# A change to a kernel

A Trainium2 kernel in Tile for eight cores. Each change is traced through the code before it is run; then its result is given, and at the end why.

## The reference

~~~python
import jax, jax.numpy as jnp
from jax import lax
import numpy as np
D_MODEL = 1024
BATCH = 1
SEQ = 512
DEPTH = 1
DEC_BATCH = 1
DEC_SEQ = 1024
PAST_LEN = 128
N_FOURIER_GROUPS = 4
FOURIER_GROUP_DIM = 128
FOURIER_WIDTH = N_FOURIER_GROUPS * FOURIER_GROUP_DIM
N_RET_HEADS = 8
RET_QK_DIM = 64
RET_V_DIM = 128
RET_QK_WIDTH = N_RET_HEADS * RET_QK_DIM
RET_V_WIDTH = N_RET_HEADS * RET_V_DIM
CHUNK = 128
ROPE_THETA = 10000.0
D_FF = 2816
CONV_WIDTH = 3
NORM_EPS = 1e-6
GN_EPS = 1e-5
IN_SPLITS = [FOURIER_WIDTH, RET_QK_WIDTH, RET_QK_WIDTH, RET_V_WIDTH, RET_V_WIDTH, D_MODEL, D_MODEL]
IN_WIDTH = sum(IN_SPLITS)
kernel_name = "hybrid_fnet_retention_convglu_encoder"
def rms_norm(x, g):
    xf = x.astype(jnp.float32)
    y = xf * lax.rsqrt(jnp.mean(xf * xf, axis=-1, keepdims=True) + NORM_EPS)
    return (y * g.astype(jnp.float32)).astype(x.dtype)
def rotary(x):
    s, d = x.shape[1], x.shape[-1]
    inv = ROPE_THETA ** (-jnp.arange(0, d, 2, dtype=jnp.float32) / d)
    ang = jnp.arange(s, dtype=jnp.float32)[:, None] * inv[None, :]
    cos = jnp.cos(ang)[None, :, None, :]
    sin = jnp.sin(ang)[None, :, None, :]
    xf = x.astype(jnp.float32)
    x1, x2 = xf[..., : d // 2], xf[..., d // 2:]
    return jnp.concatenate([x1 * cos - x2 * sin, x1 * sin + x2 * cos], axis=-1)
def fourier_mix(f):
    b, s, _ = f.shape
    fg = f.reshape(b, s, N_FOURIER_GROUPS, FOURIER_GROUP_DIM).astype(jnp.float32)
    y = jnp.fft.fft2(fg, axes=(1, 3), norm="ortho").real
    return y.reshape(b, s, FOURIER_WIDTH).astype(f.dtype)
def retention_direction(q, k, v, log_gamma, include_diag):
    b, s, h, dk = q.shape
    dv = v.shape[-1]
    n_chunks = s // CHUNK
    def chunks(t):
        return t.reshape(b, n_chunks, CHUNK, h, t.shape[-1]).transpose(1, 0, 3, 2, 4)
    qc, kc, vc = chunks(q), chunks(k), chunks(v)
    pos = jnp.arange(CHUNK, dtype=jnp.float32)
    diff = pos[:, None] - pos[None, :]
    mask = (diff >= 0) if include_diag else (diff > 0)
    inner_decay = jnp.where(mask[None], jnp.exp(log_gamma[:, None, None] * jnp.maximum(diff, 0.0)[None]), 0.0)
    q_decay = jnp.exp(log_gamma[:, None] * (pos + 1.0)[None])[..., None]
    k_decay = jnp.exp(log_gamma[:, None] * (CHUNK - 1.0 - pos)[None])[..., None]
    chunk_decay = jnp.exp(log_gamma * CHUNK)[:, None, None]
    def step(state, inp):
        qi, ki, vi = inp
        scores = jnp.einsum('bhqd,bhkd->bhqk', qi, ki) * inner_decay
        o = jnp.einsum('bhqk,bhke->bhqe', scores, vi) + jnp.einsum('bhqd,bhde->bhqe', qi * q_decay, state)
        state = chunk_decay * state + jnp.einsum('bhkd,bhke->bhde', ki * k_decay, vi)
        return state, o
    s0 = jnp.zeros((b, h, dk, dv), jnp.float32)
    _, o = lax.scan(step, s0, (qc, kc, vc))
    return o.transpose(1, 0, 3, 2, 4).reshape(b, s, h, dv)
def bidirectional_retention(q, k, v, g, decay_logit):
    b, s = q.shape[0], q.shape[1]
    log_gamma = jax.nn.log_sigmoid(decay_logit.astype(jnp.float32))
    qr = rotary(q) * (RET_QK_DIM ** -0.5)
    kr = rotary(k)
    vf = v.reshape(b, s, N_RET_HEADS, RET_V_DIM).astype(jnp.float32)
    o_fwd = retention_direction(qr, kr, vf, log_gamma[0], True)
    o_bwd = retention_direction(qr[:, ::-1], kr[:, ::-1], vf[:, ::-1], log_gamma[1], False)[:, ::-1]
    o = o_fwd + o_bwd
    mu = jnp.mean(o, axis=-1, keepdims=True)
    var = jnp.mean(jnp.square(o - mu), axis=-1, keepdims=True)
    o = (o - mu) * lax.rsqrt(var + GN_EPS)
    return o.reshape(b, s, RET_V_WIDTH).astype(v.dtype) * jax.nn.silu(g)
def encoder_layer(x, norm1_g, w_in, w_four_proj, w_ret_proj, w_out, ret_decay_logit,
                  norm2_g, w_up, conv_w, conv_b, w_down):
    b, s, _ = x.shape
    u = rms_norm(x, norm1_g)
    proj = u @ w_in
    f, q, k, v, g_ret, g_a, g_b = jnp.split(proj, list(np.cumsum(IN_SPLITS[:-1])), axis=-1)
    branch_a = fourier_mix(f) @ w_four_proj
    q = q.reshape(b, s, N_RET_HEADS, RET_QK_DIM)
    k = k.reshape(b, s, N_RET_HEADS, RET_QK_DIM)
    branch_b = bidirectional_retention(q, k, v, g_ret, ret_decay_logit) @ w_ret_proj
    merged = jax.nn.sigmoid(g_a) * branch_a + jax.nn.sigmoid(g_b) * branch_b
    x = x + merged @ w_out
    u2 = rms_norm(x, norm2_g)
    h_gate, h_val = jnp.split(u2 @ w_up, 2, axis=-1)
    hp = jnp.pad(h_gate, ((0, 0), (1, 1), (0, 0)))
    h_conv = hp[:, :-2] * conv_w[0] + hp[:, 1:-1] * conv_w[1] + hp[:, 2:] * conv_w[2] + conv_b
    x = x + (jax.nn.gelu(h_conv, approximate=False) * h_val) @ w_down
    return x
def setup_float32(seed: int = 0) -> dict:
    key = jax.random.key(0)
    ks = jax.random.split(key, 16)
    f32 = jnp.float32
    gamma0 = 1.0 - 2.0 ** (-5.0 - np.arange(N_RET_HEADS, dtype=np.float32))
    logit0 = jnp.asarray(np.log(gamma0 / (1.0 - gamma0)).astype(np.float32))
    decay_logit = logit0[None, None, :] + 0.05 * jax.random.normal(ks[7], (DEPTH, 2, N_RET_HEADS), f32)
    return {
        "x_prompt": jax.random.normal(ks[0], (BATCH, SEQ, D_MODEL), f32),
        "x_sample": jax.random.normal(ks[1], (DEC_BATCH, DEC_SEQ, D_MODEL), f32),
        "norm1_g": 1.0 + 0.02 * jax.random.normal(ks[2], (DEPTH, D_MODEL), f32),
        "w_in": jax.random.normal(ks[3], (DEPTH, D_MODEL, IN_WIDTH), f32) * D_MODEL ** -0.5,
        "w_four_proj": jax.random.normal(ks[4], (DEPTH, FOURIER_WIDTH, D_MODEL), f32) * FOURIER_WIDTH ** -0.5,
        "w_ret_proj": jax.random.normal(ks[5], (DEPTH, RET_V_WIDTH, D_MODEL), f32) * RET_V_WIDTH ** -0.5,
        "w_out": jax.random.normal(ks[6], (DEPTH, D_MODEL, D_MODEL), f32) * D_MODEL ** -0.5,
        "ret_decay_logit": decay_logit,
        "norm2_g": 1.0 + 0.02 * jax.random.normal(ks[8], (DEPTH, D_MODEL), f32),
        "w_up": jax.random.normal(ks[9], (DEPTH, D_MODEL, 2 * D_FF), f32) * D_MODEL ** -0.5,
        "conv_w": jax.random.normal(ks[10], (DEPTH, CONV_WIDTH, D_FF), f32) * CONV_WIDTH ** -0.5,
        "conv_b": 0.01 * jax.random.normal(ks[11], (DEPTH, D_FF), f32),
        "w_down": jax.random.normal(ks[12], (DEPTH, D_FF, D_MODEL), f32) * D_FF ** -0.5,
        "final_norm_g": 1.0 + 0.02 * jax.random.normal(ks[13], (D_MODEL,), f32),
    }
def reference_float32(x_prompt, x_sample, norm1_g, w_in, w_four_proj, w_ret_proj, w_out, ret_decay_logit,
              norm2_g, w_up, conv_w, conv_b, w_down, final_norm_g):
    def trunk(x):
        for l in range(DEPTH):
            x = encoder_layer(x, norm1_g[l], w_in[l], w_four_proj[l], w_ret_proj[l], w_out[l],
                              ret_decay_logit[l], norm2_g[l], w_up[l], conv_w[l], conv_b[l], w_down[l])
        return rms_norm(x, final_norm_g)
    y_prompt = trunk(x_prompt)
    y_sample = trunk(x_sample)
    return (y_prompt, y_sample)
_drawn_inputs = setup_float32
def setup_float32(seed=0):
    import zlib
    import numpy as np
    out = dict(_drawn_inputs(seed))
    spreads = {}
    factors = {'norm1_g': 3.409, 'norm2_g': 4.077, 'conv_b': 23.395, 'final_norm_g': 7.509}
    for name, (base, spread) in spreads.items():
        noise = np.random.default_rng([zlib.crc32(name.encode()), seed]).standard_normal(out[name].shape)
        drawn = base * np.exp(spread * noise) if base else spread * noise
        out[name] = __import__('jax').numpy.asarray(drawn.astype(out[name].dtype))
    for name, factor in factors.items():
        out[name] = (out[name] * factor).astype(out[name].dtype)
    return out
def setup_inputs():
    return {k: jnp.asarray(v).astype(jnp.bfloat16) for k, v in setup_float32(0).items()}
def reference(**inputs):
    out = reference_float32(**{k: v.astype(jnp.float32) for k, v in inputs.items()})
    return jax.tree.map(lambda v: v.astype(jnp.bfloat16), out)
~~~

## The kernel

This version passes the check below. Parts that the changes do not touch are left out, as marked.

~~~python
import math
import ml_dtypes
import numpy as np
import concourse.bass as bass
import concourse.tile as tile
from concourse import mybir
from concourse.libnrt import (
    PhysicalAddress,
    get_dma_mask_from_physical,
    logical_to_physical_core_id,
)
BF = mybir.dt.bfloat16
F32 = mybir.dt.float32
I32 = mybir.dt.int32
AF = mybir.ActivationFunctionType
OP = mybir.AluOpType
AX = mybir.AxisListType
NCOL = 1542
PB = 2
SB = 516
XN = 1584
XPB = 16
XSB = 544
def input_shard_spec():
    return {"ret_decay_logit": (None, None, ("core_a", "core_b", "hbm"))}
def _tables():
    t = {}
    inv = 10000.0 ** (-np.arange(0, 64, 2, dtype=np.float64) / 64)
    ang = np.arange(1024)[:, None] * inv[None, :]
    c, s = np.cos(ang), np.sin(ang)
    rope = np.concatenate([c, -s, s], axis=1)
    t["rope"] = rope.reshape(8, 128, 96).transpose(1, 0, 2).astype(ml_dtypes.bfloat16)
    a = 2 * np.pi * ((np.arange(256)[:, None] * np.arange(512)[None, :]) % 512) / 512
    tab = np.stack([np.cos(a), -np.sin(a)], 0).reshape(2, 2, 128, 512)
    t["fs"] = tab.transpose(2, 0, 1, 3).astype(ml_dtypes.bfloat16)
    p1 = 2 * np.pi * np.arange(512) / 1024
    p2 = 2 * np.pi * np.arange(256) / 512
    tw = np.concatenate(
        [np.cos(p1).reshape(4, 128), np.cos(p2).reshape(2, 128), np.sin(p1).reshape(4, 128), np.sin(p2).reshape(2, 128)], 0
    )
    t["tw"] = tw.T.astype(np.float32)
    a = 2 * np.pi * ((np.arange(128)[:, None] * np.arange(128)[None, :]) % 128) / 128
    cc, ss = np.cos(a) / math.sqrt(128), np.sin(a) / math.sqrt(128)
    t["ch"] = np.concatenate(
        [cc[:, 64:65], cc[:, 0:32], 0 * ss[:, 64:65], ss[:, 0:32], cc[:, 32:33], cc[:, 32:64], -ss[:, 32:33], ss[:, 32:64]], 1
    ).astype(ml_dtypes.bfloat16)
    j = np.arange(128)[:, None].astype(np.float64)
    i = np.arange(128)[None, :].astype(np.float64)
    eq = np.where(j < 64, i + 1, 128 - i)
    pos = np.concatenate([eq, np.maximum(i - j, 0), np.maximum(j - i, 0), 127 - j, j, t.pop("tw")], 1)
    t["pos"] = pos.astype(np.float32)
    t["pair4"] = (np.equal.outer(np.arange(128) % 32, np.arange(128) % 32) / 1024).astype(np.float32)
    t["pair"] = (np.equal.outer(np.arange(128) % 64, np.arange(128) % 64) / 1024).astype(np.float32)
    mk = np.zeros((128, 2, 2, 66))
    mk[np.arange(65), 0, 0, np.arange(1, 66)] = 1
    mk[127, 0, 1, 0] = 1
    mk[np.arange(63, 128), 1, 0, np.arange(65)] = 1
    mk[0, 1, 1, 65] = 1
    t["mk"] = mk.reshape(128, 264).astype(ml_dtypes.bfloat16)
    t["id"] = np.eye(128).astype(ml_dtypes.bfloat16)
    return t
def _a2a_masks(src_phys, dst_phys):
    taken = 0
    out = {}
    order = sorted(range(8), key=lambda r: bin(get_dma_mask_from_physical(src_phys, dst_phys[r])).count("1"))
    for r in order:
        free = get_dma_mask_from_physical(src_phys, dst_phys[r]) & ~taken
        es = [e for e in range(16) if free >> e & 1][:2]
        assert len(es) == 2
        m = sum(1 << e for e in es)
        taken |= m
        out[r] = m
    return out
def kernel(tc: tile.TileContext, ins: dict, outs: list) -> None:
    nc = tc.nc
    tabs = {k: nc.inline_tensor(v, name="tab_" + k) for k, v in _tables().items()}
    x_p, x_s = ins["x_prompt"], ins["x_sample"]
    w_in = ins["w_in"]
# ... lines 79 to 81 left out
    ):
        A1, A2, BB, CC = 0, 49920, 49920 + 90112, 49920 + 90112 + 49152
        cnt = [0]
        def at(off, shape, dt, name):
            return big.tile(shape, dt, name=name, offset=off)
        class Bump:
            def __init__(self, off, end):
                self.off, self.end = off, end
            def __call__(self, shape, dt, name):
                n = int(np.prod(shape[1:])) * mybir.dt.size(dt)
                n = (n + 31) // 32 * 32
                t = at(self.off, shape, dt, name)
                self.off += n
                assert self.off <= self.end, (name, self.off, self.end)
                return t
        def mm():
            cnt[0] += 1
            return ps.tile([128, 512], F32, name=f"mm{cnt[0]}", tag="mm", bufs=8)
        def tr():
            return mm()[:].bitcast(BF).rearrange("p (a b) -> p a b", b=128)
# ... lines 102 to 108 left out
        ta = c([128, 8, 196], BF, "ta")
        tb = c([128, 8, 196], BF, "tb")
        yrecv = c([128, 4, 196], BF, "yrecv")
        rrecv = c([128, 8, 196], BF, "rrecv")
# ... lines 113 to 128 left out
        wv = a([128, 8, 128], BF, "wv")
        qq = at(o_raw, [128, 12, 128], BF, "qq")
        zk = at(o_raw + 3072, [128, 12, 64], BF, "zk")
        o_t = a.off
        wfT = a([128, 8, 128], BF, "wfT")
        vrows = a([128, 128], BF, "vrows")
        vrows1 = a([128, 128], BF, "vrows1")
        chn = a([128, 66], BF, "chn")
        mk = a([128, 132], BF, "mk")
        kf0 = a([128, 12, 128], BF, "kf0")
        kb0 = a([128, 12, 128], BF, "kb0")
        wall = a([128, 8, 322], BF, "wall")
        fsT = a([128, 2, 2, 512], BF, "fsT")
        lhsC = a([128, 6, 128], BF, "lhsC")
        lhsS = a([128, 6, 128], BF, "lhsS")
        lc2 = a([128, 6, 128], BF, "lc2")
        ls2 = a([128, 6, 128], BF, "ls2")
        ftm = a([128, 3, 4, 66], BF, "ftm")
        rope = a([128, 8, 96], BF, "rope")
        rtmp = [a([128, 4, 128], BF, f"rtmp{i}") for i in range(4)]
        pos = a([128, 398], F32, "pos")
        tw = pos[:, 386:398]
        rob = a([128, 196], BF, "rob")
        dtm = a([128, 128], F32, "dtm")
        qdec = a([128, 128], BF, "qdec")
        dmat = a([128, 128], BF, "dmat")
        proj = a([128, 12, 322], BF, "proj")
        qkT = a([128, 3, 8, 128], BF, "qkT")
        qfbT = a([128, 12, 128], BF, "qfbT")
        sT = a([128, 12, 128], BF, "sT")
        S = a([128, 12, 128], F32, "S")
        Sb = a([128, 12, 128], BF, "Sb")
        o_osq = a.off
        osq = [a([128, 4, 128], BF, f"osq{i}") for i in range(2)]
        rtok = [a([128, 4, 128], BF, f"rtok{i}") for i in range(2)]
        ybuf = a([64, NCOL], BF, "ybuf")
        o_rbuf = a.off
        rbuf = a([128, NCOL], BF, "rbuf")
        wg = [at(BB + 8192 * i, [128, 8, 512], BF, f"wg{i}") for i in range(6)]
        wfour = at(A1 + 25344, [128, 4, 1024], BF, "wfour")
        wret = at(A1 + 25344 + 8192, [128, 8, 1024], BF, "wret")
        wout = at(A1, [128, 8, 1024], BF, "wout")
        sc = nc.scalar
        sy = nc.sync
        ve = nc.vector
        gp = nc.gpsimd
# ... lines 175 to 177 left out
        ve.memset(wz[:], 0.0)
        gp.dma_start(out=ident[:], in_=tabs["id"][:, :])
        gp.dma_start(out=vrows1[0:8, :], in_=ins["norm1_g"][0].rearrange("(k p) -> k p", p=128))
        gp.dma_start(out=lgb[:], in_=ins["ret_decay_logit"][0].rearrange("a b -> b a").to_broadcast([128, 2]))
        sy.dma_start_transpose(out=xT[:, :, XSB : XSB + 128], in_=x_s[0, 0:128, :])
        gp.memset(nexp[:], math.e)
        gp.memset(S[:, 0, :], 0.0)
# ... lines 185 to 196 left out
        def xload(i, n=2):
            src = x_s[0, 128 * i : 128 * (i + n), :] if i < 8 else x_p[0, 128 * (i - 8) : 128 * (i - 8 + n), :]
            sy.dma_start_transpose(out=xT[:, :, xoff[i] : xoff[i] + 128 * n], in_=src)
        pa_ = sc.partition_id()
        sc.dma_start(out=wqk[:, :, 0:64], in_=w_k[:, :, bass.ds(pa_ * 64 + 512, 64)])
        sc.dma_start(out=wqk[:, :, 64:128], in_=w_k[:, :, bass.ds(pa_ * 64 + 1024, 64)])
        sc.dma_start(out=wv[:], in_=w_k[:, :, bass.ds(pa_ * 128 + 1536, 128)])
        ps_ = sy.partition_id()
        sy.dma_start(out=chn[:], in_=tabs["ch"][:, bass.ds((ps_ % 2) * 66, 66)])
        xload(1, 1)
        sy.dma_start_transpose(
            out=wfT[:].rearrange("p k d -> p (k d)").unsqueeze(1), in_=w_in[0][:, bass.ds((ps_ // 2) * 128, 128)]
        )
        pid = ve.partition_id()
        xload(2, 1)
        xload(3, 1)
        sy.dma_start(out=pos[:], in_=tabs["pos"][:, :])
        xload(4)
        xload(6)
        sy.dma_start(out=rope[:], in_=tabs["rope"][:, :, :])
        xload(8)
        xload(10)
        sy.dma_start(out=mk[:], in_=tabs["mk"][:, bass.ds((ps_ % 2) * 132, 132)])
        def load_wg(i, eng=sy):
            c0 = 2560 + (512 * i + 1024) % 3072
            eng.dma_start(out=wg[i][:], in_=w_k[:, :, c0 : c0 + 512])
        load_wg(0)
        sy.dma_start(out=fsT[:], in_=tabs["fs"][:, :, :, :])
        load_wg(1)
        sy.dma_start(out=vrows[8:16, :], in_=ins["norm2_g"][0].rearrange("(k p) -> k p", p=128))
        sy.dma_start(out=vrows[16:82, :], in_=ins["conv_w"][0].flatten().rearrange("(k p) -> k p", p=128))
        sy.dma_start(out=vrows[82:104, :], in_=ins["conv_b"][0].rearrange("(k p) -> k p", p=128))
        load_wg(2)
        def load_k(w, nm, eng=sy, k0=0, k1=8):
            src = ins[nm][0].rearrange("(k p) n -> p k n", p=128)
            for k in range(k0, k1, 2):
                eng.dma_start(out=w[:, k : k + 2, :], in_=src[:, k : k + 2, :])
        def load_late():
            for i in (3, 4, 5):
                load_wg(i)
            src = ins["w_four_proj"][0].rearrange("(g c) n -> c g n", c=128)
            for p0, r0, n in ((0, 64, 1), (1, 0, 32), (33, 97, 31), (64, 96, 1), (65, 32, 32), (97, 65, 31)):
                sy.dma_start(out=wfour[p0 : p0 + n, :, :], in_=src[r0 : r0 + n, :, :])
            load_k(wret, "w_ret_proj", k1=2)
        def rsq(y, v, eps, eng=ve):
            n = y.shape[-1]
            eng.tensor_scalar(out=y, in0=v, scalar1=eps, scalar2=None, op0=OP.add)
            gp.tensor_tensor(out=y, in0=y, in1=nhalf[0 : y.shape[0], 0:n], op=OP.pow)
        g1 = vecs[:, 104:112]
        g2 = vecs[:, 8:16]
        lgx = small[:, 0:2]
        lab = small[:, 2:4]
        labs = small[:, 12:14]
        lg = small[:, 4:6]
        lgq = small[:, 6:7]
        kd = small[:, 7:9]
        g128 = small[:, 9:10]
        ln8 = vecs[:, 112:113]
        ve.memset(ln8, -math.log(8.0))
        def decay():
            ve.scalar_tensor_tensor(out=labs, in0=lgb[:], scalar=-1.0, in1=lgb[:], op0=OP.mult, op1=OP.min)
            ve.tensor_scalar(out=lgx, in0=lgb[:], scalar1=0.0, scalar2=None, op0=OP.min)
            gp.tensor_tensor(out=lab, in0=nexp[:], in1=labs, op=OP.pow)
            sc.activation(out=lab, in_=lab, func=AF.Ln, bias=1.0)
            gp.tensor_tensor(out=lg, in0=lgx, in1=lab, op=OP.subtract)
            gp.tensor_copy(out=lgq[0:64], in_=lg[0:64, 0:1])
            gp.tensor_copy(out=lgq[64:128], in_=lg[64:128, 1:2])
        def decay_tables():
            sc.activation(out=g128, in_=lgq, func=AF.Exp, scale=128.0)
            sc.activation(out=qdec[:], in_=pos[:, 0:128], func=AF.Exp, scale=lgq, bias=ln8)
            ve.tensor_scalar(out=dtm[:], in0=pos[:, 128:256], scalar1=lg[:, 0:1], scalar2=None, op0=OP.mult)
            ve.scalar_tensor_tensor(
                out=dtm[:], in0=pos[:, 256:384], scalar=lg[:, 1:2], in1=dtm[:], op0=OP.mult, op1=OP.add
            )
            sc.activation(out=dmat[:], in_=dtm[:], func=AF.Exp, bias=ln8)
            sc.activation(out=kd[:, 0:1], in_=pos[:, 384:385], func=AF.Exp, scale=lg[:, 0:1])
            sc.activation(out=kd[:, 1:2], in_=pos[:, 385:386], func=AF.Exp, scale=lg[:, 1:2])
        wps = mm()
        def warm(n):
            for _ in range(n):
                pe.matmul(wps[:], lhsT=ones[:], rhs=wz[:], start=True, stop=True)
        vmean = small[:, 16:24]
        wsc = at(o_osq + 1024, [128, 128], BF, "wsc")
        def wall_prep():
            vp = tr()
            pe.transpose(vp[:, 0, 0:8], vrows1[0:8, :], ident[0:8, 0:8])
            ve.tensor_copy(out=g1, in_=vp[:, 0, 0:8])
            gp.tensor_tensor(
                out=wall[:, 4:6, 66:194], in0=wqk[:, 4:6, :], in1=g1[:, 4:6].unsqueeze(2).to_broadcast([128, 2, 128]), op=OP.mult
            )
            for k in range(4):
                ve.tensor_scalar(out=wall[:, k, 66:194], in0=wqk[:, k, :], scalar1=g1[:, k : k + 1], scalar2=None, op0=OP.mult)
            for k in range(6, 8):
                sc.activation(out=wall[:, k, 66:194], in_=wqk[:, k, :], func=AF.Copy, scale=g1[:, k : k + 1])
        def wall_v():
            for k in range(5, 8):
                sc.activation(out=wsc[:], in_=wv[:, k, :], func=AF.Copy, accum_out=vmean[:, k : k + 1])
            ve.tensor_reduce(out=vmean[:, 0:5], in_=wv[:, 0:5, :], axis=AX.X, op=OP.add)
            ve.scalar_tensor_tensor(
                out=vmean[:, 0:5], in0=vmean[:, 0:5], scalar=-1.0 / 128, in1=g1[:, 0:5], op0=OP.mult, op1=OP.mult
            )
            for k in range(5):
                ve.tensor_scalar(
                    out=wall[:, k, 194:322], in0=wv[:, k, :], scalar1=g1[:, k : k + 1], scalar2=vmean[:, k : k + 1],
                    op0=OP.mult, op1=OP.add,
                )
                if k == 0:
                    ve.scalar_tensor_tensor(
                        out=vmean[:, 5:8], in0=vmean[:, 5:8], scalar=-1.0 / 128, in1=g1[:, 5:8], op0=OP.mult, op1=OP.mult
                    )
            for k in range(5, 8):
                sc.activation(
                    out=wall[:, k, 194:322], in_=wv[:, k, :], func=AF.Identity, scale=g1[:, k : k + 1], bias=vmean[:, k : k + 1]
                )
        def wall_f():
            wms = []
            for half in range(2):
                wm = mm()
                for k in range(4):
                    pe.matmul(wm[:, 66 * k : 66 * (k + 1)], lhsT=wfT[:, 4 * half + k, :], rhs=chn[:], start=True, stop=True)
                wms.append(wm)
            for half in range(2):
                ve.tensor_tensor(
                    out=wall[:, 4 * half : 4 * half + 4, 0:66],
                    in0=wms[half][:, 0:264].rearrange("p (k n) -> p k n", k=4),
                    in1=g1[:, 4 * half : 4 * half + 4].unsqueeze(2).to_broadcast([128, 4, 66]),
                    op=OP.mult,
                )
        def vecs_prep():
            vp = tr()
            pe.transpose(vp[:, 0, :], vrows[:], ident[:])
            ve.tensor_copy(out=vecs[:, 0:104], in_=vp[:, 0, 0:104])
# ... lines 329 to 333 left out
        def sqa(j, eng):
            o = xoff[2 * j]
            xs = xT[:, :, o : o + 256]
            if eng is sc:
                sc.activation(out=sq8[j % 3][:], in_=xs, func=AF.Square)
            else:
                eng.tensor_tensor(out=sq8[j % 3][:], in0=xs, in1=xs, op=OP.mult)
        def sqh(*js):
            for j in js:
                ve.tensor_tensor(out=sq4[j % 2][:], in0=sq8[j % 3][:, 0:4, :], in1=sq8[j % 3][:, 4:8, :], op=OP.add)
            for j in js:
                ve.tensor_tensor(out=sq2[j % 2][:], in0=sq4[j % 2][:, 0:2, :], in1=sq4[j % 2][:, 2:4, :], op=OP.add)
            for j in js:
                o = xoff[2 * j]
                ve.tensor_tensor(out=sqsum[:, o : o + 256], in0=sq2[j % 2][:, 0, :], in1=sq2[j % 2][:, 1, :], op=OP.add)
        def rst_mm(lo):
            q = mm()
            for t in range(lo, lo + 4):
                pe.matmul(q[:, t - lo : t - lo + 1], lhsT=sqsum[:, xoff[t] : xoff[t] + 128], rhs=mcol[:], start=True, stop=True)
            y = small[:, rcol[lo] : rcol[lo] + 4]
            ve.tensor_scalar(out=y, in0=q[:, 0:4], scalar1=1e-6, scalar2=None, op0=OP.add)
        def rst_pow(lo):
            y = small[:, rcol[lo] : rcol[lo] + 4]
            gp.tensor_tensor(out=y, in0=y, in1=nhalf[:], op=OP.pow)
        def rst(lo):
            rst_mm(lo)
            rst_pow(lo)
        pps = {}
        def pmm(t, ks=range(8), c0=0, c1=322):
            if t not in pps:
                pps[t] = mm()
            p = pps[t]
            for k in ks:
                pe.matmul(
                    p[:, c0:c1], lhsT=xT[:, k, xoff[t] : xoff[t] + 128], rhs=wall[:, k, c0:c1], start=k == 0, stop=k == 7
                )
        def pev(t):
            sc.activation(out=proj[:, t, :], in_=pps[t][:, 0:322], func=AF.Copy, scale=small[:, rcol[t] : rcol[t] + 1])
        rcnt = [0]
        def ropes(t0, c0):
# ... lines 374 to 377 left out
            def half(h):
                return lambda: ve.tensor_tensor(
                    out=b4[:, :, h::2, :], in0=src[:, :, 1 - h :: 2, :],
                    in1=rope[:, c0 : c0 + 4, 32 + 32 * h : 64 + 32 * h].unsqueeze(2).to_broadcast([128, 4, 2, 32]), op=OP.mult,
                )
            def add(o, lo, en):
                return lambda: en.tensor_tensor(out=o, in0=a_[:, :, lo : lo + 64], in1=b_[:, :, lo : lo + 64], op=OP.add)
            return [
                lambda: ve.tensor_tensor(
# ... lines 387 to 390 left out
                half(1),
                add(zk[:, t0 : t0 + 4, :], 64, ve),
                add(qq[:, t0 : t0 + 4, 0:64], 0, ve),
                add(qq[:, t0 : t0 + 4, 64:128], 0, gp),
            ]
        def run(fs):
            for f_ in fs:
                f_()
        def kfb(t0, en, which=None):
            for d in (0, 1) if which is None else (which,):
                o = (kf0, kb0)[d][:, t0 : t0 + 4, 64 * d : 64 * d + 64]
                en.tensor_scalar(out=o, in0=zk[:, t0 : t0 + 4, :], scalar1=kd[:, d : d + 1], scalar2=None, op0=OP.mult)
        def ret_tp(t0):
            p = tr()
            for i in range(4):
                pe.transpose(p[:, i, :], qq[:, t0 + i, :], ident[:])
            for i in range(2):
                pe.transpose(p[:, 4 + i, :], zk[:, t0 + 2 * i : t0 + 2 * i + 2, :].rearrange("p a b -> p (a b)"), ident[:])
            g = t0 // 4
            sc.activation(out=qkT[:, g, 0:6, :], in_=p[:, 0:6, :], func=AF.Copy)
        def ret_qfb(t0):
            ve.tensor_tensor(
                out=qfbT[:, t0 : t0 + 4, :], in0=qkT[:, t0 // 4, 0:4, :],
                in1=qdec[:].unsqueeze(1).to_broadcast([128, 4, 128]), op=OP.mult,
            )
# ... lines 416 to 430 left out
        def ret_kv(t0, n):
            kvs = kv_ps[t0] = []
            for g in range(n // 4):
                p = mm()
                for i in range(4):
                    t, u = t0 + 4 * g + i, t0 + n - 1 - (4 * g + i)
                    if 4 * g + i == n - 1:
                        break
                    sl = p[:, 128 * i : 128 * (i + 1)]
                    pe.matmul(sl[0:64], lhsT=kf0[:, t, 0:64], rhs=proj[:, t, 194:322], start=True, stop=True)
                    pe.matmul(sl[64:128], lhsT=kb0[:, u, 64:128], rhs=proj[:, u, 194:322], start=True, stop=True)
                kvs.append(p)
        def ret_state(t0, i):
            ve.scalar_tensor_tensor(
                out=S[:, t0 + i + 1, :], in0=S[:, t0 + i, :], scalar=g128,
                in1=kv_ps[t0][i // 4][:, 128 * (i % 4) : 128 * (i % 4 + 1)], op0=OP.mult, op1=OP.add,
            )
        def ret_sb(t0, n):
            ve.tensor_copy(out=Sb[0:64, t0 : t0 + n, :], in_=S[0:64, t0 : t0 + n, :])
            sc.activation(out=Sb[64:128, t0 : t0 + n, :], in_=S[64:128, t0 : t0 + n, :][:, ::-1, :], func=AF.Copy)
# ... lines 451 to 466 left out
        def ret_back(t0, u):
            p = tr()
            for i in range(4):
                pe.transpose(p[:, i, :], rtok[u][:, i, :], ident[:])
            sc.activation(
                out=rbuf[:, coff[t0] : coff[t0] + 512], in_=p[:, 0:4, :].rearrange("p t n -> p (t n)"), func=AF.Copy, scale=0.5
            )
        def fourier_pre(t0, n, l0, en):
# ... lines 475 to 480 left out
            def part(ap, c0):
                return ap[:, :, c0 + 2 : c0 + 33][:, :, ::-1]
            fs = []
            E = lambda **kw: fs.append(lambda: en.tensor_tensor(**kw))
            E(out=lc[:, :, 0:33], in0=f0[:, :, 0:33], in1=f1[:, :, 0:33], op=OP.add)
            E(out=lc[:, :, 33:64], in0=part(f0, 0), in1=part(f1, 0), op=OP.add)
            E(out=ls[:, :, 0:33], in0=f0[:, :, 33:66], in1=f1[:, :, 33:66], op=OP.add)
            fs.append(lambda: en.tensor_scalar(out=ls[:, :, 33:64], in0=ls[:, :, 2:33][:, :, ::-1], scalar1=-1.0, scalar2=None, op0=OP.mult))
            E(out=o, in0=f0, in1=f1, op=OP.subtract)
            E(out=m1, in0=o, in1=tw[:, l0 : l0 + h].unsqueeze(2).to_broadcast([128, h, 66]), op=OP.mult)
            E(out=m2, in0=o, in1=tw[:, 6 + l0 : 6 + l0 + h].unsqueeze(2).to_broadcast([128, h, 66]), op=OP.mult)
            E(out=lc[:, :, 64:97], in0=m1[:, :, 0:33], in1=m2[:, :, 33:66], op=OP.subtract)
            E(out=lc[:, :, 97:128], in0=part(m1, 0), in1=part(m2, 33), op=OP.add)
            E(out=ls[:, :, 64:97], in0=m2[:, :, 0:33], in1=m1[:, :, 33:66], op=OP.add)
            E(out=ls[:, :, 97:128], in0=part(m2, 0), in1=part(m1, 33), op=OP.subtract)
            for d_, s_ in ((lc2, lc), (ls2, ls)):
                E(out=d_[:, l0 : l0 + q, :], in0=s_[:, 0:q, :], in1=s_[:, q:h, :], op=OP.add)
                E(out=d_[:, l0 + q : l0 + h, :], in0=s_[:, 0:q, :], in1=s_[:, q:h, :], op=OP.subtract)
            return fs
        def fourier_mm(n, l0, s0):
# ... lines 501 to 503 left out
            N = 32 * n
# ... lines 505 to 514 left out
            for e in range(2):
# ... lines 516 to 518 left out
                )
        def tok_rstd(sq, y):
            q = mm()
            n = len(sq)
            for e, (lo, hi) in enumerate(((0, 128), (128, 196))):
                for k in range(n):
                    pe.matmul(q[0 : hi - lo, e : e + 1], lhsT=sq[k][:, lo:hi], rhs=mcol[:], start=k == 0, stop=k == n - 1)
            ve.tensor_scalar(out=y[:, 0:1], in0=q[:, 0:1], scalar1=1e-6, scalar2=None, op0=OP.add)
            ve.tensor_scalar(out=y[0:68, 1:2], in0=q[0:68, 1:2], scalar1=1e-6, scalar2=None, op0=OP.add)
            gp.tensor_tensor(out=y, in0=y, in1=nhalf[:, 0:2], op=OP.pow)
        def bcast(y, diag):
            ve.tensor_scalar(out=diag[:, 0:128], in0=ident[:], scalar1=y[:, 0:1], scalar2=None, op0=OP.mult)
            ve.tensor_scalar(out=diag[0:68, 128:196], in0=ident[0:68, 0:68], scalar1=y[0:68, 1:2], scalar2=None, op0=OP.mult)
            q = mm()
            pe.matmul(q[:, 0:128], lhsT=ones[:], rhs=diag[:, 0:128], start=True, stop=True)
            pe.matmul(q[:, 128:196], lhsT=ones[0:68, :], rhs=diag[0:68, 128:196], start=True, stop=True)
            return q
        WS, WP = slice(66, 196), slice(0, 66)
        own = small[:, 120:125]
        def own_xo_s():
            ve.tensor_copy(out=xo[:, :, WS], in_=xT[:, :, bass.ds(pid * 128 + XSB - 1, 130)])
            gp.tensor_tensor(out=uo[:, :, WS], in0=xo[:, :, WS], in1=g1.unsqueeze(2).to_broadcast([128, 8, 130]), op=OP.mult)
        def own_xo_p():
            ve.tensor_copy(out=xo[:, :, WP], in_=xT[:, :, bass.ds(pid * 64 + XPB - 1, 66)])
            gp.tensor_tensor(out=uo[:, :, WP], in0=xo[:, :, WP], in1=g1.unsqueeze(2).to_broadcast([128, 8, 66]), op=OP.mult)
        def own_bc(w):
            q = mm()
            pe.matmul(q[:, 0 : w.stop - w.start], lhsT=ones[:], rhs=dg[:, w], start=True, stop=True)
            sc.activation(out=rob[:, w], in_=q[:, 0 : w.stop - w.start], func=AF.Copy)
        def own_dg_s():
            ve.tensor_copy(out=own[:, 0:3], in_=rs_s[:, bass.ds(pid, 3)])
            for lo, hi, i, e in ((67, 195, 1, slice(0, 128)), (66, 67, 0, slice(127, 128)), (195, 196, 2, slice(0, 1))):
                ve.tensor_scalar(out=dg[:, lo:hi], in0=ident[:, e], scalar1=own[:, i : i + 1], scalar2=None, op0=OP.mult)
        def own_dg_p():
            ve.tensor_copy(out=own[:, 3:4], in_=rs_p[:, bass.ds(pid // 2 + 1, 1)])
            ve.tensor_copy(out=own[:, 4:5], in_=rs_p[:, bass.ds(pid // 2 + (pid % 2) * 2, 1)])
            ve.tensor_scalar(out=dg[:, WP], in0=mk[:, 0:66], scalar1=own[:, 3:4], scalar2=None, op0=OP.mult)
            ve.scalar_tensor_tensor(out=dg[:, WP], in0=mk[:, 66:132], scalar=own[:, 4:5], in1=dg[:, WP], op0=OP.mult, op1=OP.add)
        def own_uo(w):
            n = w.stop - w.start
            ve.tensor_tensor(out=uo[:, :, w], in0=uo[:, :, w], in1=rob[:, w].unsqueeze(1).to_broadcast([128, 8, n]), op=OP.mult)
        gps = {}
        def gate_mm(m, w, es=(0, 1)):
            p = gps.setdefault(m, None) or mm()
            gps[m] = p
            for e in es:
                mt = m + e
                for k in range(8):
                    pe.matmul(
                        p[:, 196 * e + w.start : 196 * e + w.stop],
                        lhsT=wg[mt // 4][:, k, 128 * (mt % 4) : 128 * (mt % 4 + 1)],
                        rhs=uo[:, k, w], start=k == 0, stop=k == 7,
                    )
        def gate(m, w=slice(0, 196), es=(0, 1)):
            gate_mm(m, w, es)
            p = gps[m]
            dst_t = (ta, tb, sgr)[m // 8]
            j = m % 8
            p3 = p[:, 0:392].rearrange("p (e n) -> p e n", e=2)
            sc.activation(out=dst_t[:, j : j + 2, :], in_=p3, func=AF.Tanh, scale=0.5)
            if m >= 16:
                ve.scalar_tensor_tensor(
                    out=sgr[:, j : j + 2, :], in0=sgr[:, j : j + 2, :], scalar=1.0, in1=p3, op0=OP.add, op1=OP.mult
                )
        ET = mybir.EngineType
        with tc.manual_schedule(engines={ET.PE, ET.DVE, ET.Activation, ET.Pool}):
            warm(8)
            decay()
            wall_prep()
            warm(4)
            pmm(0, c0=66, c1=194)
            wall_v()
            warm(5)
            pmm(1, c0=66, c1=194)
            wall_f()
            pmm(0, c0=194)
            pmm(1, c0=194)
            pmm(0, c1=66)
            pmm(1, c1=66)
            pmm(2)
            sqa(0, ve)
            sqh(0)
            sqa(1, sc)
            decay_tables()
            sqh(1)
            for z in (rs_s[:, 0:1], rs_s[:, 9:10], rs_p[:, 0:1], rs_p[:, 5:6]):
                gp.memset(z, 0.0)
            pmm(3)
            pmm(4)
            rst(0)
            sqa(2, sc)
            sqa(3, ve)
# ... lines 611 to 658 left out
            with tc.collective(replica_groups=[list(range(8))], shared_outs=[yrecv[:], rrecv[:]], sems=1) as cc:
# ... lines 660 to 674 left out
                ret_kv(8, 4)
                o0 = ret_out(0)
                for i in range(3):
                    ret_state(8, i)
                ret_sb(8, 4)
                o4 = ret_out(4)
                run(fourier_pre(8, 4, 4, ve)[7:])
                o0()
                gate(8)
                o8 = ret_out(8)
                o4()
                fourier_mm(8, 0, SB)
                gate(10)
                ret_back(0, 0)
                fourier_mm(4, 4, PB)
                ret_back(4, 1)
                gate_mm(12, slice(0, 196), (0,))
                o8()
                ret_back(8, 0)
                vecs_prep()
                load_k(wret, "w_ret_proj", sc, 2)
                gate(12, es=(1,))
                load_k(wout, "w_out", sc)
                for arm in tc.SwitchCoreId([mybir.EngineType.Pool], n=256):
                    h = arm.logical % 8
                    base = arm.logical - h
                    phys = [logical_to_physical_core_id(base + r, node_id_4=arm.node_id_4, trn_type="TRN2") for r in range(8)]
                    masks = _a2a_masks(arm.pa.phys, phys)
                    trs = []
                    for r in range(8):
                        pa = PhysicalAddress.from_phys(phys[r])
                        def dst(ap):
                            return bass.Dst(ap, rid=pa.rid, pnc=pa.pnc, write_sem=cc.sems[0].sem)
                        hp = 64 * (h % 2)
                        ps0, ss0 = PB - 1 + 64 * r, SB - 1 + 128 * r
                        trs.append(
                            bass.RemoteDMATransfer(
                                dma_engine_mask=masks[r],
                                pieces=[
                                    ([ybuf[:, ps0 : ps0 + 66]], [dst(yrecv[hp : hp + 64, h // 2, 0:66])]),
                                    ([ybuf[:, ss0 : ss0 + 130]], [dst(yrecv[hp : hp + 64, h // 2, 66:196])]),
                                    ([rbuf[:, ps0 : ps0 + 66]], [dst(rrecv[:, h, 0:66])]),
                                    ([rbuf[:, ss0 : ss0 + 130]], [dst(rrecv[:, h, 66:196])]),
                                ],
                                alu_op=bass.HOSTGEN_ALU_COPY,
                            )
                        )
                    cc.remote_dma_fused(trs)
                cc.wait_inc(cc.sems[0], 16, acquire=[yrecv[:], rrecv[:]], expected_ns=6000)
        with tc.manual_schedule(engines={ET.SP}):
            wu = []
            wu_k = ins["w_up"][0].rearrange("(k p) n -> p k n", p=128)
            for i in range(11):
                o = A2 + 8192 * ((i + (o_rbuf - A2) // 8192) % 11)
                g = at(o, [128, 8, 256], BF, f"wug{i}")
                v = at(o + 4096, [128, 8, 256], BF, f"wuv{i}")
                for t, c0 in ((g, 256 * i), (v, 2816 + 256 * i)):
                    for k in (0, 4):
                        sy.dma_start(out=t[:, k : k + 4, :], in_=wu_k[:, k : k + 4, c0 : c0 + 256])
                wu.append((g, v))
        for m in range(14, 24, 2):
            gate(m)
        for k in range(0, 8, 4):
            ve.tensor_tensor(out=rrecv[:, k : k + 4, :], in0=rrecv[:, k : k + 4, :], in1=sgr[:, k : k + 4, :], op=OP.mult)
        for m in range(8):
            p = mm()
            for k in range(4):
                pe.matmul(p[:, 0:196], lhsT=wfour[:, k, 128 * m : 128 * (m + 1)], rhs=yrecv[:, k, :], start=k == 0, stop=k == 3)
            for k in range(8):
                pe.matmul(p[:, 196:392], lhsT=wret[:, k, 128 * m : 128 * (m + 1)], rhs=rrecv[:, k, :], start=k == 0, stop=k == 7)
            ve.scalar_tensor_tensor(out=ta[:, m, :], in0=ta[:, m, :], scalar=1.0, in1=p[:, 0:196], op0=OP.add, op1=OP.mult)
            ve.scalar_tensor_tensor(out=tb[:, m, :], in0=tb[:, m, :], scalar=1.0, in1=p[:, 196:392], op0=OP.add, op1=OP.mult)
            ve.tensor_tensor(out=ta[:, m, :], in0=ta[:, m, :], in1=tb[:, m, :], op=OP.add)
        b = Bump(BB, BB + 49152)
        hT = b([128, 22, 194], BF, "hT")
        fing = b([128, 512], BF, "fing")
        pair = b([128, 128], F32, "pair")
        NB = (512, 256, 256, 256, 256)
        fing4 = b([128, 256], BF, "fing4")
        pair4 = b([128, 128], F32, "pair4")
        recv = [b([128, n // 128, 1024], BF, f"recv{i}") for i, n in enumerate(NB)]
        for rv in recv:
            gp.memset(rv[:], 0.0)
        epsc = b([128, 1], F32, "epsc")
        gp.memset(epsc[:], 1e-6)
        x2 = xo
        for m in range(8):
            p = mm()
            for k in range(8):
                pe.matmul(p[:, 0:196], lhsT=wout[:, k, 128 * m : 128 * (m + 1)], rhs=ta[:, k, :], start=k == 0, stop=k == 7)
            ve.scalar_tensor_tensor(out=x2[:, m, :], in0=p[:, 0:196], scalar=0.5, in1=xo[:, m, :], op0=OP.mult, op1=OP.add)
            sc.activation(out=uo[:, m, :], in_=x2[:, m, :], func=AF.Copy, scale=g2[:, m : m + 1])
            sc.activation(out=tb[:, m, :], in_=x2[:, m, :], func=AF.Square)
        wd = []
        wd_k = ins["w_down"][0].rearrange("(k p) n -> p k n", p=128)
        for i in range(11):
            d = at(A1 + 4096 * i, [128, 2, 1024], BF, f"wd{i}")
            wd.append(d)
        for i in range(11):
            sy.dma_start(out=wd[i][:], in_=wd_k[:, 2 * i : 2 * i + 2, :])
        fg = ins["final_norm_g"].rearrange("(h n) -> h n", h=2)
        for h in range(2):
            sy.dma_start(out=fing[64 * h : 64 * h + 64, :], in_=fg[h : h + 1, :].to_broadcast([64, 512]))
        sy.dma_start(out=pair[:], in_=tabs["pair"][:, :])
        sy.dma_start(out=pair4[:], in_=tabs["pair4"][:, :])
        fg = ins["final_norm_g"].rearrange("(h n) -> h n", h=4)
        for h in range(4):
            sy.dma_start(out=fing4[32 * h : 32 * h + 32, :], in_=fg[h : h + 1, :].to_broadcast([32, 256]))
        outb = [b([128, n], BF, f"outb{i}") for i, n in enumerate(NB)]
        zb = [b([128, 512], F32, f"zb{i}") for i in range(2)]
        fsq = b([128, 512], BF, "fsq")
        hgs = [b([128, 196], BF, f"hg{i}") for i in range(3)]
        hcs = [b([128, 194], BF, f"hc{i}") for i in range(3)]
        ges = [b([128, 194], BF, f"ge{i}") for i in range(3)]
        fsm = b([128, 32], F32, "fsm")
        r2b = b([128, 196], BF, "r2b")
        def up_mm(i):
            g, v = wu[i // 2]
            cs = slice(128 * (i % 2), 128 * (i % 2) + 128)
            p = mm()
            for k in range(8):
                pe.matmul(p[:, 0:196], lhsT=g[:, k, cs], rhs=uo[:, k, :], start=k == 0, stop=k == 7)
            for k in range(8):
                pe.matmul(p[:, 196:390], lhsT=v[:, k, cs], rhs=uo[:, k, 1:195], start=k == 0, stop=k == 7)
            return p[:, 0:196], p[:, 196:390]
        def up_post(i, pg, pv):
            hg, hc, ge = hgs[i % 3], hcs[i % 3], ges[i % 3]
            def cw(j):
                return vecs[:, 16 + 22 * j + i : 17 + 22 * j + i]
            ve.tensor_tensor(out=hg[:], in0=pg, in1=r2b[:], op=OP.mult)
            sc.activation(out=hc[:], in_=hg[:, 1:195], func=AF.Identity, scale=cw(1), bias=vecs[:, 82 + i : 83 + i])
            ve.scalar_tensor_tensor(out=hc[:], in0=hg[:, 0:194], scalar=cw(0), in1=hc[:], op0=OP.mult, op1=OP.add)
            ve.scalar_tensor_tensor(out=hc[:], in0=hg[:, 2:196], scalar=cw(2), in1=hc[:], op0=OP.mult, op1=OP.add)
            sc.activation(out=ge[:], in_=hc[:], func=AF.Gelu)
            gp.tensor_tensor(out=ge[:], in0=ge[:], in1=r2b[:, 1:195], op=OP.mult)
            ve.tensor_tensor(out=hT[:, i, :], in0=ge[:], in1=pv, op=OP.mult)
        first = []
        for i in range(2):
            for w in wu[0]:
                first.append((mm(), w, slice(128 * i, 128 * (i + 1))))
        for ks in (range(0, 6), range(6, 7), range(7, 8)):
            for p, w, cs in first:
                for k in ks:
                    pe.matmul(p[:, 0:196], lhsT=w[:, k, cs], rhs=uo[:, k, :], start=k == 0, stop=k == 7)
        f = [fsm[:, 24 + 2 * i : 26 + 2 * i] for i in range(4)]
        gp.memset(f[0], 1.0)
        tok_rstd([tb[:, k, :] for k in range(8)], f[0])
        p2 = up_mm(2)
        rq = bcast(f[0], dg)
        ve.tensor_copy(out=r2b[:], in_=rq[:, 0:196])
        up_post(0, first[0][0][:, 0:196], first[1][0][:, 1:195])
        up_post(1, first[2][0][:, 0:196], first[3][0][:, 1:195])
        up_post(2, *p2)
        for i in range(3, 22):
            up_post(i, *up_mm(i))
        blocks = [(64, 2, 0, 0, 0)] + [(32, 4, 66 + 32 * i, 1, 32 * i) for i in range(4)]
        dps = []
        def down_mm(bi, ks):
            T, G, h0, _, _ = blocks[bi]
            N = 1024 // G
            if ks[0] == 0:
                p = mm()
                dps.append(p)
                for m in range(N // 128):
                    for q in range(G):
                        pe.matmul(
                            p[T * q : T * q + T, 128 * m : 128 * (m + 1)],
# ... lines 842 to 851 left out
        def down_post(bi):
            T, G, h0, oi, row = blocks[bi]
            N = 1024 // G
            p = dps[bi]
            f = [fsm[:, 4 * bi + q : 4 * bi + q + 1] for q in range(3)]
            fg_, pair_ = (fing, pair) if G == 2 else (fing4, pair4)
            sc.activation(out=fsq[:, 0:N], in_=p[:, 0:N], func=AF.Square, accum_out=f[0])
            z = zb[bi % 2]
# ... lines 860 to 867 left out
            for arm in tc.SwitchCoreId([mybir.EngineType.Pool], n=256):
# ... lines 869 to 871 left out
                pa = PhysicalAddress.from_phys(phys[0])
                sem = gc.sems[5 if bi == 4 and r >= 4 else bi]
                pieces = []
                for q_ in range(G):
# ... lines 876 to 887 left out
                if r == 0:
                    tot = [bin(get_dma_mask_from_physical(q, phys[0])).count("1") for q in phys]
                    if bi == 4:
                        gc.wait_inc(gc.sems[4], sum(tot[0:4]), acquire=[rv[:, 0, :]])
                        gc.wait_inc(gc.sems[5], sum(tot[4:8]), acquire=[rv[:, 1, :]])
                    else:
                        gc.wait_inc(gc.sems[bi], sum(tot), acquire=[rv[:]])
            if G == 2:
                sy.dma_start(out=outs[oi][0].rearrange("(a p) c -> p a c", p=128), in_=rv[:])
            else:
                ov = outs[oi][0].rearrange("(a r t) c -> a r t c", a=2, r=4)
                for a_ in range(2):
                    sy.dma_start(out=ov[a_, :, row : row + T, :], in_=rv[:, a_, :])
        with tc.collective(replica_groups=[list(range(8))], shared_outs=[rv[:] for rv in recv], sems=6) as gc:
            ko = range(22)
# ... lines 903 to 912 left out
~~~

## The check

Each version is built for the chip and then run in the instruction-level simulator with its race detector on. The run must end, and the outputs must be finite and agree with the reference within bounds. A version can fail by a data race, a semaphore race, a deadlock, NaN or inf, wrong values, a read of memory that it has not written, or a refusal by the build. The simulator fills memory that was never written with NaN and refuses most reads of bytes that still belong to an earlier tile. Tile gives a tile its slot at its first write; tiles of one tag take their slots in the order in which the code first writes them, while other ready work may be reordered; a deadlock over slots is found when the kernel is built.

## Change 1, to the kernel above

~~~diff
--- before.py
+++ after.py
@@ -47,8 +47,9 @@
     j = np.arange(128)[:, None].astype(np.float64)
     i = np.arange(128)[None, :].astype(np.float64)
     eq = np.where(j < 64, i + 1, 128 - i)
-    pos = np.concatenate([eq, np.maximum(i - j, 0), np.maximum(j - i, 0), 127 - j, j, t.pop("tw")], 1)
-    t["pos"] = pos.astype(np.float32)
+    pos = np.concatenate([eq, np.maximum(i - j, 0), np.maximum(j - i, 0), 127 - j, j], 1).astype(ml_dtypes.bfloat16)
+    raw = np.ascontiguousarray(t.pop("tw").astype(np.float32)).view(ml_dtypes.bfloat16)
+    t["pos"] = np.concatenate([pos, raw], 1)
     t["pair4"] = (np.equal.outer(np.arange(128) % 32, np.arange(128) % 32) / 1024).astype(np.float32)
     t["pair"] = (np.equal.outer(np.arange(128) % 64, np.arange(128) % 64) / 1024).astype(np.float32)
     mk = np.zeros((128, 2, 2, 66))
@@ -146,8 +147,8 @@
         ftm = a([128, 3, 4, 66], BF, "ftm")
         rope = a([128, 8, 96], BF, "rope")
         rtmp = [a([128, 4, 128], BF, f"rtmp{i}") for i in range(4)]
-        pos = a([128, 398], F32, "pos")
-        tw = pos[:, 386:398]
+        pos = a([128, 410], BF, "pos")
+        tw = pos[:, 386:410].bitcast(F32)
         rob = a([128, 196], BF, "rob")
         dtm = a([128, 128], F32, "dtm")
         qdec = a([128, 128], BF, "qdec")
@@ -258,6 +259,7 @@
             ve.tensor_scalar(out=lgx, in0=lgb[:], scalar1=0.0, scalar2=None, op0=OP.min)
             gp.tensor_tensor(out=lab, in0=nexp[:], in1=labs, op=OP.pow)
             sc.activation(out=lab, in_=lab, func=AF.Ln, bias=1.0)
+        def decay_b():
             gp.tensor_tensor(out=lg, in0=lgx, in1=lab, op=OP.subtract)
             gp.tensor_copy(out=lgq[0:64], in_=lg[0:64, 0:1])
             gp.tensor_copy(out=lgq[64:128], in_=lg[64:128, 1:2])
@@ -292,19 +294,13 @@
             for k in range(5, 8):
                 sc.activation(out=wsc[:], in_=wv[:, k, :], func=AF.Copy, accum_out=vmean[:, k : k + 1])
             ve.tensor_reduce(out=vmean[:, 0:5], in_=wv[:, 0:5, :], axis=AX.X, op=OP.add)
-            ve.scalar_tensor_tensor(
-                out=vmean[:, 0:5], in0=vmean[:, 0:5], scalar=-1.0 / 128, in1=g1[:, 0:5], op0=OP.mult, op1=OP.mult
-            )
-            for k in range(5):
-                ve.tensor_scalar(
+            ve.scalar_tensor_tensor(out=vmean, in0=vmean, scalar=-1.0 / 128, in1=g1, op0=OP.mult, op1=OP.mult)
+            for k in range(6):
+                (gp if k == 5 else ve).tensor_scalar(
                     out=wall[:, k, 194:322], in0=wv[:, k, :], scalar1=g1[:, k : k + 1], scalar2=vmean[:, k : k + 1],
                     op0=OP.mult, op1=OP.add,
                 )
-                if k == 0:
-                    ve.scalar_tensor_tensor(
-                        out=vmean[:, 5:8], in0=vmean[:, 5:8], scalar=-1.0 / 128, in1=g1[:, 5:8], op0=OP.mult, op1=OP.mult
-                    )
-            for k in range(5, 8):
+            for k in range(6, 8):
                 sc.activation(
                     out=wall[:, k, 194:322], in_=wv[:, k, :], func=AF.Identity, scale=g1[:, k : k + 1], bias=vmean[:, k : k + 1]
                 )
@@ -587,6 +583,7 @@
             wall_prep()
             warm(4)
             pmm(0, c0=66, c1=194)
+            decay_b()
             wall_v()
             warm(5)
             pmm(1, c0=66, c1=194)
@@ -692,9 +689,7 @@
                 o8()
                 ret_back(8, 0)
                 vecs_prep()
-                load_k(wret, "w_ret_proj", sc, 2)
                 gate(12, es=(1,))
-                load_k(wout, "w_out", sc)
                 for arm in tc.SwitchCoreId([mybir.EngineType.Pool], n=256):
                     h = arm.logical % 8
                     base = arm.logical - h
@@ -720,6 +715,10 @@
                             )
                         )
                     cc.remote_dma_fused(trs)
+                gp.memset(wret[:, 2:8, 0:1], 0.0)
+                gp.memset(wout[:, :, 0:1], 0.0)
+                load_k(wret, "w_ret_proj", k0=2)
+                load_k(wout, "w_out")
                 cc.wait_inc(cc.sems[0], 16, acquire=[yrecv[:], rrecv[:]], expected_ns=6000)
         with tc.manual_schedule(engines={ET.SP}):
             wu = []
@@ -765,6 +764,9 @@
             ve.scalar_tensor_tensor(out=x2[:, m, :], in0=p[:, 0:196], scalar=0.5, in1=xo[:, m, :], op0=OP.mult, op1=OP.add)
             sc.activation(out=uo[:, m, :], in_=x2[:, m, :], func=AF.Copy, scale=g2[:, m : m + 1])
             sc.activation(out=tb[:, m, :], in_=x2[:, m, :], func=AF.Square)
+            for lv in (1, 2, 4):
+                if (m + 1) % (2 * lv) == 0:
+                    ve.tensor_tensor(out=tb[:, m, :], in0=tb[:, m - lv, :], in1=tb[:, m, :], op=OP.add)
         wd = []
         wd_k = ins["w_down"][0].rearrange("(k p) n -> p k n", p=128)
         for i in range(11):
@@ -818,7 +820,7 @@
                     pe.matmul(p[:, 0:196], lhsT=w[:, k, cs], rhs=uo[:, k, :], start=k == 0, stop=k == 7)
         f = [fsm[:, 24 + 2 * i : 26 + 2 * i] for i in range(4)]
         gp.memset(f[0], 1.0)
-        tok_rstd([tb[:, k, :] for k in range(8)], f[0])
+        tok_rstd([tb[:, 7, :]], f[0])
         p2 = up_mm(2)
         rq = bcast(f[0], dg)
         ve.tensor_copy(out=r2b[:], in_=rq[:, 0:196])
~~~

### Trace

1. Hunks in order.
 - `_tables`: `pos` becomes bf16 [128, 410]: 386 number columns plus 24 holding the raw bits of the twelve fp32 `tw` columns.
 - Tile `pos` becomes `[128, 410]` BF; `tw = pos[:, 386:410].bitcast(F32)`.
 - `decay` is split; its three last Pool instructions move into `decay_b`.
 - `wall_v`: one scaling of all 8 `vmean` columns; `wall` k = 5 moves from Activation to Pool.
 - `decay_b()` is called after `pmm(0, c0=66, c1=194)`.
 - The Activation-queue loads of `wret` 2..7 and `wout` go. After `remote_dma_fused` come two Pool memsets and the same loads on SP.
 - A tree of adds over `tb`; `tok_rstd` receives only `tb[:, 7, :]`.

2. Table values. `eq` lies in 1..128, the two maxima in 0..127, and `127 - j` and `j` in 0..127. bf16 holds every integer up to 256 exactly, so nothing changes numerically. Columns: 128 + 128 + 128 + 1 + 1 = 386. `tw` is 4 + 2 + 4 + 2 = 12 columns of fp32. `tw.T` may be Fortran ordered, and `ascontiguousarray` is applied before `.view`, so the last axis goes 12 → 24. 386 + 24 = 410, equal to the tile. Both concatenated parts are bf16.

3. Is the bitcast aligned? Column 386 is byte 772, and 772 / 4 = 193; `Bump` rounds each size to 32 bytes. Offsets are multiples of 4 if the base is (A2 = 49920 = 32 · 1560). The Trainium skill's SBUF page demands a start at a multiple of the element size, which holds. `tw[:, 6 + l0 : ...]` still indexes twelve fp32 columns, with a maximum of 6 + 4 + 2 = 12.

4. Can a low half of an fp32 cosine look like a bf16 NaN? Yes: bits 14..7 all ones occur in about one value of 256, and the table has 1536 values. Who reads those columns as bf16? `decay_tables` reads 0:128, 128:256, 256:384, 384:385 and 385:386; none reaches 386. Engines read them only through `tw` as fp32. The DMA `out=pos[:], in_=tabs["pos"][:, :]` has bf16 on both sides, so no cast, and bits move unchanged. Whether a finiteness test is applied to the payload of a copy cannot be read from the code; the final outputs hold no such bits. This remains the uncertain item.

5. Readers with the new dtype. Activation with bf16 `in_` and fp32 `scale=lgq`; `tensor_scalar` bf16 → fp32 `dtm`; `scalar_tensor_tensor` with in0 bf16 and in1 fp32. All operands start at partition 0 in SBUF. Engines compute in fp32 internally, so mixed input is fine.

6. Layout. `pos` was 1592 → 1600 bytes and is now 820 → 832, so later `a` tiles move down by 768. `wsc` is at `o_osq + 1024`, still exactly over `osq1`. The rotation `(o_rbuf - A2) // 8192` may drop by one. Then `wug`/`wuv` occupy the eleven slots in another order; the `% 11` still makes a permutation covering 90112 bytes, and `wu` carries tile objects, not offsets. Nothing grows.

7. `decay_b`. Does a reader of `lg` or `lgq` come before it? The visible ones are in `decay_tables`, called after `sqa(1, sc)`. `decay` still writes `labs`, `lgx`, `lab`; between the halves sits the `wall` 4:6 multiply on Pool, which touches `wqk`, `g1` and `wall`. `small` columns 0:2, 2:4, 4:6, 6:7 are not overwritten by `wall_prep` or `pmm(0)`. `vmean` is 16:24, disjoint. Closed by the call order.

8. `wall_v`. Columns 5, 6, 7 come from Activation `accum_out`, columns 0..4 from the vector reduce of `wv[:, 0:5, :]`. The single `scalar_tensor_tensor(out=vmean, in0=vmean, ..., in1=g1)` covers 8 columns once each: -sum/128 · g1. Was any column scaled twice? The two old scalings are both removed, so no. It needs a cross-engine wait on the three activations, which Tile derives from the overlap. Coverage of `wall[:, k, 194:322]`: k = 0..4 vector, 5 Pool, 6 and 7 Activation. The Pool form has SBUF operands only and two fp32 `[P, 1]` scalars, or the same pair as the vector form had. Pool touches no PSUM.

9. Moved loads. `wret` k pieces: `k0=2` gives 2:4, 4:6, 6:8; piece 0:2 comes from `load_late`. `wout`: 0:2, 2:4, 4:6, 6:8. Every byte is loaded. The memsets write column 0 of `wret` k 2..7 and of `wout` k 0..7, bytes the DMA rewrites. Could the zero land after the load? Both touch the same elements of one tile, so a write-after-write dependency makes SP wait for Pool. The PE reads depend on the DMAs.

10. Does `wout` overwrite live bytes? It takes A1 to A1 + 16384; what lived there is in lines left out (`xT`, 8 · 1584 · 2 = 25344 bytes, fits exactly below `wfour`). Its first writer is now the Pool memset rather than an Activation DMA. The visible readers, `pmm`, `sqa` and `own_xo_*`, precede this place in text. The release of the old tile depends on all its accessors, so the memset waits for them. `wret` already took its place through `load_late`.

11. Deadlock? Pool: the fused send, memset, memset, then `cc.wait_inc`. The memsets wait for earlier readers on PE, vector and others, none of which needs the received data. SP: `wret`/`wout` loads wait for Pool memsets, which stand before the receive wait. The `wu` loads wait for `rbuf`/`ybuf` release, that is, for the sends, already issued. Even if SP placed `wu` first, no send needs `wout`. Peers get their data from the send ahead of the memsets. No cycle. No increment of `cc.sems[0]` changes; 16 masks' bits remain.

12. Removed Activation DMAs: their waits served only these tiles. `gate(12, es=(1,))` uses `wg`, `uo`, PSUM and `tb`, not `wret`.

13. `tb` tree. m = 0: none. m = 1: lv 1 gives tb1 = 0+1. m = 3: lv 1 gives 2+3, lv 2 adds tb1, giving 0..3; lv 4 tests 4 % 8, no. m = 5: tb5 = 4+5. m = 7: 6+7, plus tb5 gives 4..7, plus tb3 gives 0..7. All eight squares appear once. The old gate values in `tb` were consumed by the add into `ta` in the previous loop.

14. `tok_rstd` with one element: n = 1, start and stop both true, two PSUM columns; the sum is over 128 partitions with `mcol`, same scale as before. Three bf16 roundings on positive sums cost a fraction of a percent per partition, averaged by the 128-way sum. `sqh` forms the same kind of bf16 pairwise adds, so it is an elementwise add, no accumulating reduction. The in-place output equals in1 exactly, element by element.

15. Weighing. No hunk yields a certain fault. The riskiest new access is the SP load into `wout` and `wret` beside Pool's memsets, closed by `gp.memset(wret[:, 2:8, 0:1], 0.0)` and `gp.memset(wout[:, :, 0:1], 0.0)` sharing elements with every load piece. The remaining doubt is the NaN-like bf16 bits in the table copy. The forecast is a pass.

Verdict before the run: it passes the check (chance of passing: 82 in 100).

### Result

The version produced NaN or inf.

~~~text
concourse.bass_interp.WorkerFailure: Worker process crashed during simulation: 1 (exit code 1), 2 (exit code 1), 3 (exit code 1), 4 (exit code 1), 5 (exit code 1), 6 (exit code 1), 7 (exit code 1), 8 (exit code 1)
Worker 1 raised bass_rust.NonfiniteError: tab_pos has 16 nan elements, 0.03048780487804878%
(The other workers' errors are in this exception's `raised`, and on stderr.)
~~~

## Trying a fix

Step 4 named this mechanism: in `tab_pos`, low halves of fp32 `tw` values read as bf16. The message's 16 NaNs are 0.03048780487804878% of 128 · 410 elements. The line with `.view(ml_dtypes.bfloat16)` set it off. A repair must move `tw` as fp32, from its own table.

~~~diff
--- before.py
+++ after.py
@@ -49,6 +49,6 @@
     eq = np.where(j < 64, i + 1, 128 - i)
     pos = np.concatenate([eq, np.maximum(i - j, 0), np.maximum(j - i, 0), 127 - j, j], 1).astype(ml_dtypes.bfloat16)
-    raw = np.ascontiguousarray(t.pop("tw").astype(np.float32)).view(ml_dtypes.bfloat16)
-    t["pos"] = np.concatenate([pos, raw], 1)
+    t["pos"] = pos
+    t["tw"] = np.ascontiguousarray(t["tw"])
     t["pair4"] = (np.equal.outer(np.arange(128) % 32, np.arange(128) % 32) / 1024).astype(np.float32)
     t["pair"] = (np.equal.outer(np.arange(128) % 64, np.arange(128) % 64) / 1024).astype(np.float32)
@@ -212,5 +212,6 @@
         xload(2, 1)
         xload(3, 1)
-        sy.dma_start(out=pos[:], in_=tabs["pos"][:, :])
+        sy.dma_start(out=pos[:, 0:386], in_=tabs["pos"][:, :])
+        sy.dma_start(out=tw, in_=tabs["tw"][:, :])
         xload(4)
         xload(6)
~~~

`tab_pos` then holds only integers up to 128 in bf16, and `tab_tw` holds finite fp32 cosines and sines, so neither table has a NaN. The two loads cover bf16 columns 0:386 and 386:410 of `pos`, which is the whole tile, without a cast. The tile's size is unchanged. The extra load brings one more dependency, which Tile derives. The main risk is a second fault among the moved weight loads, which the crash hid. Chance of passing: 86 in 100.

The patched version passed the check.

The run confirms that `tab_pos` no longer holds a non-finite bf16 pattern and that the moved loads hid no second fault; the patched version was not run on a chip. The patch only quiets the check, since the same fp32 bits reach the same bytes of `pos`. It gives up the single table load for two. The try said that a repair must give `tw` its own table, which is too strict: in the kernel before the change `tw` shared one table with `pos`, all of it fp32, and that kernel passes. The `np.ascontiguousarray` line was not tested alone, so its need is not proven.

## Why change 1 failed

The message names `tab_pos`, the inline table, not a computed result. The simulator tests the operand that a plain `dma_start` reads, in the dtype of the view it is read through. The load `in_=tabs["pos"][:, :]` reads the table as bf16 with no bitcast, so the test objects there, before `bitcast(F32)` can matter. Before the change the whole table was fp32, and its twiddles were finite at that dtype. The arithmetic of the failing version was already right.

On a chip only the checker objects: source and destination share a dtype, so nothing casts in the DMA, and engines read columns 386 to 409 only as fp32 through `tw` (not run).

The trace in hindsight. Step 4 reached the right place and let it go. It worked out that about one low half in 256 looks like a bf16 NaN, over 1536 values, then called the payload test something that "cannot be read from the code" and fell back on the final outputs. The check as stated fails NaN or inf by itself, and `nc.inline_tensor(v, name="tab_" + k)` hands over an array whose dtype is bf16. By the step's own rate about six such elements were to be expected, and evaluating the table would have settled that some exist. Step 15 then listed this as a remaining doubt and ranked the weight loads above it; the patched version keeps those loads and passes.

Step 11 is also wrong in treating `cc.wait_inc` as a receive wait that the Pool memsets must precede. By default it executes nothing, and later accesses to `yrecv` and `rrecv` wait. Its conclusion of no cycle does not depend on that order.

To carry over. When a change packs raw fp32 bits into a bf16 constant table, evaluate the table at the dtype of each view that reads it, the load's included, and count NaN and inf patterns. The simulator here rejects them when the load reads them as bf16, even if every engine reads those bytes through a bitcast.
